# A change to a kernel

A Trainium2 kernel in Tile. Each change is traced through the code before it is run; then its result is given, and at the end why.

## The inputs

From the reference program:

~~~python
D_MODEL = 1024
BATCH = 1
SEQ = 256
DEPTH = 2
N_A_LAYERS = DEPTH // 2
N_B_LAYERS = DEPTH - N_A_LAYERS
MLSTM_HEADS = 4
MLSTM_INNER = 2 * D_MODEL
MLSTM_HEAD_DIM = MLSTM_INNER // MLSTM_HEADS
CONV_WIDTH = 4
MLSTM_CHUNK = 128
ATTN_HEADS = 16
ATTN_HEAD_DIM = D_MODEL // ATTN_HEADS
MOBA_BLOCK = 256
MOBA_TOPK = 3
MOBA_QCHUNK = 32
N_EXPERTS = 16
N_GROUPS = 4
EXPERTS_PER_GROUP = N_EXPERTS // N_GROUPS
MOE_TOPK = 2
D_FF_EXPERT = 512
MOE_ROW_BLOCK = 256
DEEPNORM_ALPHA = (2.0 * DEPTH) ** 0.25
DEEPNORM_BETA = (8.0 * DEPTH) ** -0.25
LN_EPS = 1e-5
N_MOD_PER_LAYER = 6
kernel_name = 'hybrid_mlstm_moba_groupmoe'
~~~

The reference program's inputs, by name, type and shape:

~~~text
x: float32 [1, 256, 1024]
c: float32 [1, 1024]
w_ada: float32 [1024, 14336]
b_ada: float32 [14336]
ln_g: float32 [2, 2, 1024]
ln_b: float32 [2, 2, 1024]
a_w_in: float32 [1, 1024, 4096]
a_conv_w: float32 [1, 4, 2048]
a_conv_b: float32 [1, 2048]
a_wq: float32 [1, 4, 512, 512]
a_wk: float32 [1, 4, 512, 512]
a_wv: float32 [1, 4, 512, 512]
a_w_if: float32 [1, 2048, 8]
a_b_if: float32 [1, 8]
a_gn_g: float32 [1, 2048]
a_skip: float32 [1, 2048]
a_w_out: float32 [1, 2048, 1024]
b_w_kv: float32 [1024, 2048]
b_wq: float32 [1, 1024, 1024]
b_wo: float32 [1, 1024, 1024]
moe_w_router: float32 [1024, 16]
moe_b_router: float32 [16]
moe_w_gate: float32 [2, 16, 1024, 512]
moe_w_up: float32 [2, 16, 1024, 512]
moe_w_down: float32 [2, 16, 512, 1024]
~~~

## The kernel

This version passes the check below. Parts that the changes do not touch are left out, as marked.

~~~python
from collections import deque
from contextlib import ExitStack
import numpy as np
import concourse.bass as bass
import concourse.tile as tile
from concourse import mybir
F32 = mybir.dt.float32
F32R = mybir.dt.float32r
BF16 = mybir.dt.bfloat16
I32 = mybir.dt.int32
AF = mybir.ActivationFunctionType
OP = mybir.AluOpType
AX = mybir.AxisListType
PSUM = bass.MemoryType.PSUM
P = 128
D = 1024
S = 256
NT = S // P
KD = D // P
DI = 2048
KI = DI // P
NH = 4
DH = DI // NH
AH = 16
E = 16
NG = 4
F = 512
SLOTS = 64
ALPHA = (2.0 * 2) ** 0.25
EPS = 1e-5
RING = 10
RING2 = 7
RATE = (1.0, 1.2, 1.2)
ON_PE = ()
AHEAD = 100
POOL_LO = 2
QZ = 3
BACC = dict(dynamic_dma_scratch_size=1024)
BIG = 1e30
PC = {}
_o = 0
for _n, _w in (("c", KD), ("bada", 112), ("lng", 32), ("lnb", 32), ("cb", KI), ("gn", KI), ("skip", KI),
               ("cw", 4 * KI), ("wif", KI * 8), ("wr", KD * E), ("bif", 2), ("br", E)):
    PC[_n] = (_o, _w)
    _o += _w
NPC = _o
CS = {}
_o = 0
for _n, _w in (("ident", P), ("hide", S), ("dist", 384), ("before", P), ("iota", SLOTS), ("idx", E), ("sel4", 32), ("self", 12), ("selr", E)):
    CS[_n] = (_o, _w)
    _o += _w
NCS = _o
def constants():
    a = np.zeros((P, NCS), np.float32)
    p = np.arange(P)[:, None]
    f = np.arange(P)[None, :]
    def put(name, v):
        o, w = CS[name]
        a[:, o:o + w] = v
    put("ident", np.eye(P))
    tri = np.where(p <= f, 0.0, BIG)
    put("hide", np.concatenate([tri, np.zeros((P, P))], 1))
    dd = (p - f).astype(np.float64)
    put("dist", np.concatenate([np.where(dd >= 0, dd, BIG), dd + P, np.where(dd >= 0, dd, BIG)], 1))
    put("before", (p < f))
    put("iota", np.arange(SLOTS)[None, :])
    put("idx", np.arange(E)[None, :])
    put("sel4", (p % 32 == 0))
    m = np.zeros((P, 12))
    for g in range(4):
        for j in range(4):
            m[32 * g + j, j] = 1
            m[32 * g + 4 + j, 4 + j] = 1
    put("self", m)
    m = np.zeros((P, E))
    for g in range(4):
        for j in range(E):
            m[32 * g + j, j] = 1
    put("selr", m)
    return a
def body(tc, **aps):
    with ExitStack() as ctx:
        _body(ctx, tc, **aps)
def _body(ctx, tc, x, w_ada, a_w_in, a_wq, a_wk, a_wv, a_w_out, b_w_kv, b_wq, b_wo, moe_w_gate, moe_w_up,
          moe_w_down, pc, rows, cst, out):
    nc = tc.nc
    V, A, G, T = nc.vector, nc.scalar, nc.gpsimd, nc.tensor
    keep = ctx.enter_context(tc.tile_pool(name="keep", bufs=1))
    small = ctx.enter_context(tc.tile_pool(name="small", bufs=2))
    ring = ctx.enter_context(tc.tile_pool(name="ring", bufs=RING))
    psA = ctx.enter_context(tc.tile_pool(name="psA", bufs=4, space=PSUM))
    psB = ctx.enter_context(tc.tile_pool(name="psB", bufs=4, space=PSUM))
    def bankA(name):
        return psA.tile([P, 512], F32, tag="A", name=name)
    def bankB(name):
        return psB.tile([P, 512], F32, tag="B", name=name)
    cs = keep.tile([P, NCS], F32, name="cs")
    pk = keep.tile([P, NPC], F32, name="pk")
    xt = keep.tile([P, NT, D], F32, name="xt")
    rw = keep.tile([P, P], F32, name="rw")
    G.memset(rw, 0.0)
    A.dma_start(pk[:, 0:KD], pc[:, 0:KD])
    A.dma_start(cs[:, 0:P], cst[:, 0:P])
    for q in range(4):
        A.dma_start(xt[:, :, 256 * q:256 * q + 256], x[:, 256 * q:256 * q + 256].rearrange("(t p) d -> p t d", p=P))
        if q == 0:
            A.dma_start(pk[:, KD:], pc[:, KD:])
    def C(name):
        o, w = CS[name]
        return cs[:, o:o + w]
    def K(name):
        o, w = PC[name]
        return pk[:, o:o + w]
    ident = C("ident")
    more = []
    work = []
    count = [0]
    def piece(name, src):
        count[0] += 1
        q = RING2 / (RING + RING2)
        pool = more[0] if more and int(count[0] * q) != int((count[0] - 1) * q) else ring
        t = pool.tile([P, 2048], F32, tag="w", name=name)
        v = t.rearrange("p (a b) -> p a b", b=src.shape[1])
        nc.sync.dma_start(v, src.rearrange("(k p) n -> p k n", p=P))
        return v
    def cols(w, j, name):
        v = [piece(f"{name}_{i}", w[512 * i:512 * i + 512, 512 * j:512 * j + 512]) for i in range(2)]
        return lambda k: v[k // 4][:, k % 4, :]
    turn = [0]
    def split(pool, src, name, n=512):
        hi = pool.tile([P, n], F32R, tag="whi", name=f"{name}h")
        lo = pool.tile([P, n], F32R, tag="wlo", name=f"{name}l")
        turn[0] += 1
        A.copy(hi, src)
        (G if turn[0] % POOL_LO == 0 else V).tensor_tensor(lo, src, hi.bitcast(F32), op=OP.subtract)
        return hi, lo
    def split_at(tile_, src):
        A.copy(tile_[:, 0, :], src)
        V.tensor_tensor(tile_[:, 1, :], src, tile_[:, 0, :].bitcast(F32), op=OP.subtract)
        return tile_[:, 0, :], tile_[:, 1, :]
    def split_to(hi, lo, src):
        A.copy(hi, src)
        V.tensor_tensor(lo, src, hi.bitcast(F32), op=OP.subtract)
    def mm3(ps, l, r, start, stop):
        T.matmul(ps, l[0], r[0], start=start, stop=False, skip_group_check=True)
        T.matmul(ps, l[0], r[1], start=False, stop=False, skip_group_check=True)
        T.matmul(ps, l[1], r[0], start=False, stop=stop, skip_group_check=True)
    def dense_cm(pool, w, ks, act, banks, name, part=None):
        for i, k in enumerate(ks):
            if part is not None and i not in part:
                continue
            pump()
            with tc.high_priority(AHEAD):
                hi, lo = split(pool, w(k), f"{name}{k}")
            h, l = act(i)
            for c in range(4):
                o = banks[c // 2][:, 256 * (c % 2):256 * (c % 2) + 256]
                mm3(o, (hi[:, P * c:P * c + P], lo[:, P * c:P * c + P]), (h, l), i == 0 and c % 2 == 0, i == len(ks) - 1)
    def dense_tm(pool, w, ks, act, banks, name):
        for i, k in enumerate(ks):
            pump()
            with tc.high_priority(AHEAD):
                wp = split(pool, w(k), f"{name}{k}")
            for t in range(NT):
                mm3(banks[t], act(i, t), wp, i == 0, i == len(ks) - 1)
    mod = keep.tile([P, 14, KD], F32, name="mod")
    coef = keep.tile([P, 8, KD], F32, name="coef")
    csil = keep.tile([P, KD], F32, name="csil")
    epsc = keep.tile([P, 1], F32, name="epsc")
    ones = keep.tile([P, 32], F32, name="ones")
# ... lines 171 to 174 left out
    before = keep.tile([P, P], BF16, name="before")
    onesq = keep.tile([P, P], BF16, name="onesq")
    G.memset(onesq, 1.0)
    def is_gate(j):
        return j < 12 and j % 3 == 2
    def ada_columns(j, hf, mr):
        pt = bankB(f"adat{j}_{hf}")
        q = slice(64 * hf, 64 * hf + 64)
        for b in range(2):
            T.transpose(pt[:, 64 * b:64 * b + 64], mr[q, P * b:P * b + P], ident[q, q])
        k = 4 * hf
        V.tensor_tensor(mod[:, j, k:k + 4].rearrange("p (g b) -> p b g", b=2),
                        pt[:, 0:P].rearrange("p (b g z) -> p b g z", b=2, g=2)[:, :, :, 0],
                        K("bada")[:, 8 * j + k:8 * j + k + 4].rearrange("p (g b) -> p b g", b=2), op=OP.add)
    def ada_load(j, hf, i):
        return piece(f"ada{j}_{hf}_{i}", w_ada[512 * i:512 * i + 512, D * j + 512 * hf:D * j + 512 * hf + 512])
    def ada_sum(j, hf, red, accs):
# ... lines 192 to 200 left out
        if not is_gate(j):
            mr = small.tile([P, 256], F32, tag="cv", name=f"mr{j}_{hf}")
        elif hf == 0:
            mr = gaterow[j] = keep.tile([P, 256], F32, tag=f"mr{j % 2}", name=f"mr{j}")
# ... lines 205 to 209 left out
    def ada_columns(j, hf, mr):
        pt = bankB(f"adat{j}_{hf}")
        q = slice(64 * hf, 64 * hf + 64)
        for b in range(2):
            T.transpose(pt[:, 64 * b:64 * b + 64], mr[q, P * b:P * b + P], ident[q, q])
        k = 4 * hf
        V.tensor_tensor(mod[:, j, k:k + 4].rearrange("p (g b) -> p b g", b=2),
                        pt[:, 0:P].rearrange("p (b g z) -> p b g z", b=2, g=2)[:, :, :, 0],
                        K("bada")[:, 8 * j + k:8 * j + k + 4].rearrange("p (g b) -> p b g", b=2), op=OP.add)
    def ada_end(j, hf, red, accs, delay):
        mr = ada_sum(j, hf, red, accs)
        for _ in range(delay):
            yield 0
        if not is_gate(j):
            ada_columns(j, hf, mr)
    def ada_steps(j, hf, nacc=1, delay=8):
        acc = [work[0].tile([P, 512], F32, tag="adacc", name=f"adacc{j}_{hf}_{i}") for i in range(nacc)]
# ... lines 227 to 237 left out
        for _ in range(delay):
            yield 0
        yield from ada_end(j, hf, ones, acc, delay // 4)
    def ada_pe(j, hf, delay=2):
# ... lines 242 to 247 left out
        pr = work[0].tile([P, 512], F32, tag="adacc", name=f"adapr{j}_{hf}")
        A.copy(pr, ps)
        yield 8
        for _ in range(delay):
            yield 0
        yield from ada_end(j, hf, C("sel4"), [pr], delay)
    def run_all(g):
        for _ in g:
            pass
# ... lines 257 to 259 left out
    def step(g):
        try:
            return next(g)
        except StopIteration:
            return None
    def pump():
        for g in list(tail):
            if step(g) is None:
                tail.remove(g)
        rate[1] = min(rate[1] + rate[0], 4.0)
        while todo and rate[1] >= 1:
            r = step(todo[0])
            if r:
                rate[1] -= r
            else:
                tail.append(todo.popleft())
    def ada_all():
        for q in (tail, todo):
            while q:
                run_all(q.popleft())
    def queue(js, r):
        rate[0] = r
        todo.extend((ada_pe if j in ON_PE else ada_steps)(j, hf) for j in js for hf in range(2))
    def gate_rows(j):
        gt = keep.tile([P, D], F32, tag="gate", name=f"gate{j}")
        for h in range(2):
            pg = bankB(f"adag{j}_{h}")
            for g in range(2):
                q = 2 * h + g
                T.matmul(pg[:, 256 * g:256 * g + 256], ident[:, 32 * q:32 * q + 1].to_broadcast([P, P]), gaterow[j],
                         start=True, stop=True)
            A.activation(gt[:, 512 * h:512 * h + 512], pg, AF.Identity, bias=ones[:, 0:1])
        return gt
    def coefs(i, ln, jsh, ks=slice(0, KD)):
        sc = coef[:, 2 * i, :]
        sh = coef[:, 2 * i + 1, :]
        V.tensor_scalar(sc[:, ks], mod[:, jsh + 1, ks], 1.0, None, op0=OP.add)
        if ln is None:
            V.tensor_copy(sh[:, ks], mod[:, jsh, ks])
        else:
            V.tensor_tensor(sh, sc, K("lnb")[:, 8 * ln:8 * ln + 8], op=OP.mult)
            V.tensor_tensor(sh, sh, mod[:, jsh, :], op=OP.add)
            V.tensor_tensor(sc, sc, K("lng")[:, 8 * ln:8 * ln + 8], op=OP.mult)
        return sc, sh
    def ln_rows(ln, pool, tag, scale):
        t = pool.tile([P, 2, D], F32, tag=tag, name=f"lnrow{ln}")
        for q in range(2):
            for h in range(2):
                pg = bankB(f"lnps{ln}_{q}_{h}")
                for z in range(4):
                    r = 32 * q + 8 * ln + 4 * h + z
                    T.matmul(pg[:, P * z:P * z + P], ident[:, r:r + 1].to_broadcast([P, P]), rw, start=True, stop=True)
                A.activation(t[:, q, 512 * h:512 * h + 512], pg, AF.Copy, scale=scale)
        return t
    def modulated(src, emit, name, k2s=range(KD // 2)):
        for k2 in k2s:
            pt = bankB(f"{name}{k2}")
            for kk in range(2):
                k = 2 * k2 + kk
                for t in range(NT):
                    T.transpose(pt[:, 256 * kk + P * t:256 * kk + P * t + P], src[:, t, P * k:P * k + P], ident)
            for kk in range(2):
                emit(2 * k2 + kk, pt[:, 256 * kk:256 * kk + 256], k2 % 2)
    def affine(dst, ps, sc, sh, k, odd):
        if odd:
            V.tensor_scalar(dst, ps, sc[:, k:k + 1], sh[:, k:k + 1], op0=OP.mult, op1=OP.add)
        else:
            A.activation(dst, ps, AF.Identity, bias=sh[:, k:k + 1], scale=sc[:, k:k + 1])
    def affine_split(hi, lo, sc, sh, nm):
        def emit(k, ps, odd):
            t = small.tile([P, S], F32, tag="cv", name=f"{nm}{k}")
            affine(t, ps, sc, sh, k, odd)
            split_to(hi[:, k, :], lo[:, k, :], t)
        return emit
    def rstd_of(dst, var):
        A.activation(dst, var, AF.Sqrt, bias=epsc)
        V.reciprocal(dst, dst)
    def add_gated(t, h, y, gate, name):
        c = slice(512 * h, 512 * h + 512)
        tmp = small.tile([P, 512], F32, tag="lntmp", name=f"lntmp{name}{t}{h}")
        V.tensor_tensor(tmp, y, gate[:, c], op=OP.mult)
        V.tensor_tensor(xt[:, t, c], xt[:, t, c], tmp, op=OP.add)
    def ln_stats(t, y, gate, name):
        st = small.tile([P, 2, 6], F32, tag="lnst", name=f"lnst{name}{t}")
        mv = small.tile([P, 2], F32, tag="lnmv", name=f"lnmv{name}{t}")
        rs = small.tile([P, 1], F32, tag="lnrs", name=f"lnrs{name}{t}")
        for h in range(2):
            if y is not None:
                add_gated(t, h, y[h], gate, name)
            V.bn_stats(st[:, h, :], xt[:, t, 512 * h:512 * h + 512])
        V.bn_aggr(mv, st)
        rstd_of(rs, mv[:, 1:2])
        return mv[:, 0:1], rs
    def normalise(t, st, on_act=False):
        if on_act:
            nb = small.tile([P, 1], F32, tag="lnnb", name=f"lnnb{count[0]}_{t}")
            V.scalar_tensor_tensor(nb, st[0], -1.0, st[1], op0=OP.mult, op1=OP.mult)
            A.activation(xt[:, t, :], xt[:, t, :], AF.Identity, bias=nb, scale=st[1])
            return
        V.tensor_scalar(xt[:, t, :], xt[:, t, :], st[0], st[1], op0=OP.subtract, op1=OP.mult)
    def ln_affine(row):
        for t in range(NT):
            G.tensor_tensor(xt[:, t, :], xt[:, t, :], row[:, 0, :], op=OP.mult)
            G.tensor_tensor(xt[:, t, :], xt[:, t, :], row[:, 1, :], op=OP.add)
    actx = ExitStack()
    pa = actx.enter_context(tc.tile_pool(name="pa", bufs=1))
    work.append(actx.enter_context(tc.tile_pool(name="worka", bufs=2)))
    ph = pa.tile([P, KD, S], F32R, name="hh")
    pl_ = pa.tile([P, KD, S], F32R, name="hl")
    xc = pa.tile([P, KI, S], F32, name="xc")
    vall = pa.tile([P, NH, NT, DH], F32, tag="vall", name="vall")
    sT = pa.tile([P, NH, 384], F32, name="sT")
    wif = pa.tile([P, KI, 32], F32, name="wif")
    G.memset(wif, 0.0)
    G.tensor_copy(wif[:, :, 0:8], K("wif").rearrange("p (k j) -> p k j", j=8))
    wsp = actx.enter_context(tc.tile_pool(name="wsp", bufs=5))
    hide = C("hide")
    cw = K("cw").rearrange("p (j k) -> p j k", j=4)
    win = {}
    banks = [[(bankA, bankB)[h // 2](f"xm{h}_{i}") for i in range(2)] for h in range(3)]
    hact = lambda k: (ph[:, k, :], pl_[:, k, :])
    def xm_dense(h, w, banks, part):
        dense_cm(wsp, w, range(KD), hact, banks, f"win{h}_", part)
    sc, sh = coef[:, 0, :], mod[:, 0, :]
    def start_ada(q):
        ps = bankB(f"adas{q}")
        for m in (1, 0):
            w = piece(f"ada{m}_{q}", w_ada[:, D * m + 256 * q:D * m + 256 * q + 256])
            acc = work[0].tile([P, 2, 256], F32, tag="adacc", name=f"adacc{m}_{q}")
# ... lines 389 to 396 left out
        mr = small.tile([P, 256], F32, tag="cv", name=f"mrs{q}")
# ... lines 398 to 406 left out
    def start_loads(q):
# ... lines 408 to 415 left out
        if q == 1:
            A.dma_start(cs[:, P:], cst[:, P:])
            A.dma_start(rw[0:96, :], rows)
            G.tensor_copy(before, C("before"))
    def start_dense(q, hs=range(3)):
        for h in hs:
            xm_dense(h, lambda k: win[h, k], banks[h], range(2 * q, 2 * q + 2))
# ... lines 423 to 430 left out
    def xm_part(h, banks=None):
# ... lines 432 to 434 left out
        xm = pa.tile([P, 4, 3 + S], F32, tag="xm", name=f"xm{h}")
# ... lines 436 to 438 left out
        mh = pa.tile([P, 4, S], F32R, tag="mh", name=f"mh{h}")
        ml = pa.tile([P, 4, S], F32R, tag="ml", name=f"ml{h}")
        split_to(mh, ml, xm[:, :, 3:3 + S])
        cv = pa.tile([P, 4, S], F32, tag="q", name=f"cv{h}")
# ... lines 443 to 446 left out
                    V.tensor_scalar(cv[:, c, :], xm[:, c, 0:S], cw[:, 0, n:n + 1], K("cb")[:, n:n + 1], op0=OP.mult, op1=OP.add)
# ... lines 448 to 450 left out
        ch = pa.tile([P, 4, S], F32R, tag="ch", name=f"ch{h}")
        cl = pa.tile([P, 4, S], F32R, tag="cl", name=f"cl{h}")
        split_to(ch, cl, xc[:, 4 * h:4 * h + 4, :])
        return mh, ml, ch, cl
    def qkv_part(h, parts):
# ... lines 456 to 461 left out
        qT = pa.tile([P, 4, S], F32, tag="q", name=f"qT{h}")
        kT = pa.tile([P, 4, S], F32, tag="k", name=f"kT{h}")
# ... lines 464 to 475 left out
    def gates_part():
# ... lines 477 to 480 left out
        sif = pa.tile([P, S], F32, name="sif")
# ... lines 482 to 485 left out
        r1 = [small.tile([NH, 2, S], F32, tag="lntmp", name=f"grow{i}") for i in range(2)]
        gi, gf, ge, gu = [r1[i // 2][:, i % 2, :] for i in range(4)]
        gl, gd = [small.tile([NH, S], F32, tag="cv", name=f"growa{i}") for i in range(2)]
        gb, gz = [work[0].tile([NH, 384], F32, tag="arg", name=f"growb{i}")[:, 0:S] for i in range(2)]
        gg, gm = ge, gu
        V.tensor_scalar(gi, pg2[0:NH, 0:S], K("bif")[0:NH, 0:1], None, op0=OP.add)
        V.tensor_scalar(gf, pg2[0:NH, S:2 * S], K("bif")[0:NH, 1:2], None, op0=OP.add)
        V.scalar_tensor_tensor(ge, gf, -1.0, gf, op0=OP.mult, op1=OP.min)
        A.activation(ge, ge, AF.Exp)
        V.tensor_scalar(gu, ge, 1.0, None, op0=OP.add)
        A.activation(gl, gu, AF.Ln)
        V.tensor_scalar(gd, gu, -1.0, None, op0=OP.add)
        V.tensor_tensor(gd, ge, gd, op=OP.subtract)
        V.reciprocal(gu, gu)
        V.tensor_tensor(gd, gd, gu, op=OP.mult)
        V.tensor_tensor(gl, gl, gd, op=OP.add)
        V.scalar_tensor_tensor(gf, gf, 0.0, gl, op0=OP.min, op1=OP.subtract)
        G.memset(gz, 0.0)
        V.tensor_tensor_scan(gb, gf, gz, 0.0, op0=OP.add, op1=OP.add)
        V.tensor_tensor(gg, gi, gb, op=OP.subtract)
        gM = pa.tile([P, S], F32, name="gM")
# ... lines 507 to 509 left out
        A.activation(gm, gm, AF.Exp, scale=-1.0)
        pcol = bankB("pgcol")
        for t in range(NT):
            T.transpose(pcol[:, 8 * t:8 * t + 4], gg[:, P * t:P * t + P], ident[0:NH, 0:NH])
            T.transpose(pcol[:, 8 * t + 4:8 * t + 8], gm[:, P * t:P * t + P], ident[0:NH, 0:NH])
        gcol = pa.tile([P, NT, 8], F32, name="gcol")
        V.tensor_copy(gcol, pcol[:, 0:16].rearrange("p (t j) -> p t j", t=2))
        return gM, gcol
    def decay_part(h, gM, gcol):
        pm = bankB(f"pm{h}")
        T.matmul(pm[:, 0:S], ident[:, h:h + 1].to_broadcast([P, P]), gM, start=True, stop=True)
        arg = work[0].tile([P, 384], F32, tag="arg", name=f"arg{h}")
        V.scalar_tensor_tensor(arg[:, 0:S], pm[:, 0:S], gcol[:, 0, h:h + 1], hide, op0=OP.subtract, op1=OP.max)
        V.scalar_tensor_tensor(arg[:, S:384], pm[:, P:S], gcol[:, 1, h:h + 1], hide[:, 0:P], op0=OP.subtract, op1=OP.max)
        A.activation(arg, arg, AF.Exp, scale=-1.0)
        V.tensor_tensor(sT[:, h, :], sT[:, h, :], arg, op=OP.mult)
    start_dense(3, range(1))
# ... lines 527 to 536 left out
    def z_dense(h, part):
        if h not in zs:
            zs[h] = cols(a_w_in, 4 + h, f"wz{h}"), [(bankA if h < 2 else bankB)(f"z{h}_{i}") for i in range(2)]
        dense_cm(wsp, zs[h][0], range(KD), hact, zs[h][1], f"wz{h}_", part)
    def z_out(h):
        sz = pa.tile([P, 4, S], F32, tag=("q", "k")[h % 2], name=f"sz{h}")
        for i in range(2):
            A.activation(sz[:, 2 * i:2 * i + 2, :], zs[h][1][i].rearrange("p (a b) -> p a b", a=2), AF.Silu)
        return sz
    def z_part(h):
        z_dense(h, range(KD))
        return z_out(h)
# ... lines 549 to 556 left out
    dr = small.tile([P, S], F32, tag="cv", name="denrow")
# ... lines 558 to 561 left out
    den = pa.tile([P, NT, NH], F32, name="den")
    pdv = pdt[:, 0:S].rearrange("p (t h z) -> p t h z", t=NT, h=NH)[:, :, :, 0]
    V.scalar_tensor_tensor(den, pdv, -1.0, gcol[:, :, 4:8], op0=OP.mult, op1=OP.max)
    V.tensor_tensor(den, den, pdv, op=OP.max)
    V.reciprocal(den, den)
    den2 = pa.tile([P, NT, NH], F32, name="den2")
    V.tensor_tensor(den2, den, den, op=OP.mult)
    def num_part(h):
# ... lines 570 to 576 left out
        mv = small.tile([P, NT, 2], F32, tag="gnmv", name=f"gnmv{h}")
        for t in range(NT):
            st = small.tile([P, 6], F32, tag="gnst", name=f"gnst{h}_{t}")
            V.bn_stats(st, nums[t])
            V.bn_aggr(mv[:, t, :], st)
        sg = small.tile([P, NT], F32, tag="sg", name=f"sg{h}")
# ... lines 583 to 585 left out
        hn = pa.tile([P, NT, DH], F32, tag="ch", name=f"hn{h}")
        nb = small.tile([P, NT], F32, tag="gnnb", name=f"gnnb{h}")
# ... lines 588 to 591 left out
    def act_part(h, hn):
        ah = pa.tile([P, 4, S], F32R, tag=("mh", "cl")[h % 2], name=f"ah{h}")
        al = pa.tile([P, 4, S], F32R, tag=("ml", "xm")[h % 2], name=f"al{h}")
        for c2 in range(2):
# ... lines 596 to 600 left out
            for c in range(2):
                n = 4 * h + 2 * c2 + c
                u = small.tile([P, S], F32, tag="cv", name=f"u{n}")
                A.activation(u, pt[:, 256 * c:256 * c + 256], AF.Copy, scale=K("gn")[:, n:n + 1])
                V.scalar_tensor_tensor(u, xc[:, n, :], K("skip")[:, n:n + 1], u, op0=OP.mult, op1=OP.add)
# ... lines 606 to 608 left out
    def wout_load(h):
        return [piece(f"wout{h}_{hf}", a_w_out[512 * h:512 * h + 512, 512 * hf:512 * hf + 512]) for hf in range(2)]
    def wout_part(h, w, ahl):
        ws = {}
        late = pa.tile([P, 4, 2, 512], F32R, tag="vall", name="wlate") if h == 3 else None
# ... lines 614 to 638 left out
        gate = wout_part(h, w, ahl)
# ... lines 640 to 643 left out
    def moe(layer, y, gate1, last):
        ln0 = 2 * layer
        jm = 6 * layer + 3
        with ExitStack() as mc:
            more.append(mc.enter_context(tc.tile_pool(name=f"ring2{layer}", bufs=RING2)))
            mc.callback(more.clear)
            pm = mc.enter_context(tc.tile_pool(name=f"pm{layer}", bufs=1))
            p2 = mc.enter_context(tc.tile_pool(name=f"pmd{layer}", bufs=2))
            sc, sh = coefs(1, ln0, jm)
            wr = pm.tile([P, KD, 32], F32, name=f"wr{layer}")
            G.memset(wr, 0.0)
            wk = K("wr").rearrange("p (k e) -> p k e", e=E)
            V.tensor_tensor(wr[:, :, 0:E], wk, sc.unsqueeze(2).to_broadcast([P, KD, E]), op=OP.mult)
            pl = bankB(f"pl{layer}")
            for k in range(KD):
                T.matmul(pl[:, 0:NT * E].rearrange("p (t e) -> p t e", t=NT), sh[:, k:k + 1].to_broadcast([P, P]),
                         wk[:, k, :].unsqueeze(1).to_broadcast([P, NT, E]), start=(k == 0), stop=False, skip_group_check=True)
            xT = p2.tile([P, NT, KD, P], F32, tag="xe", name=f"xT{layer}")
            xh = pm.tile([P, NT, D], F32R, name=f"xh{layer}")
            xl = pm.tile([P, NT, D], F32R, name=f"xl{layer}")
            for t in range(NT):
# ... lines 665 to 675 left out
                lr = small.tile([P, P], F32, tag="cv", name=f"lr{layer}_{t}")
# ... lines 677 to 681 left out
            def sm(nm, shape, dt=F32):
                return pm.tile([P] + shape, dt, name=f"{nm}_{layer}")
            def bc(t, n):
                return t.unsqueeze(len(t.shape)).to_broadcast(list(t.shape) + [n])
# ... lines 686 to 694 left out
                V.scalar_tensor_tensor(ss[:, t, :], pe[:, t, :], s2[:, t:t + 1], K("br"), op0=OP.mult, op1=OP.add)
            def losses(dst, s):
                for d, ge, lt in ((1, 0, 1), (2, 2, 2), (3, 1, 0)):
                    V.tensor_tensor(dst[:, :, d:4, ge], s[:, :, 0:4 - d], s[:, :, d:4], op=OP.is_ge)
                    V.tensor_tensor(dst[:, :, 0:4 - d, lt], s[:, :, 0:4 - d], s[:, :, d:4], op=OP.is_lt)
# ... lines 700 to 726 left out
            W = sm("W", [NT, E])
# ... lines 728 to 733 left out
            def onehot(q):
                oh = ohs[q] = p2.tile([P, NT, 4, SLOTS], F32R, tag="oh", name=f"onehot{layer}_{q}")
                for t in range(NT):
                    V.tensor_tensor(oh[:, t], bc(pos[:, t, 4 * q:4 * q + 4], SLOTS),
                                    C("iota").unsqueeze(1).to_broadcast([P, 4, SLOTS]), op=OP.is_equal)
# ... lines 739 to 743 left out
            W2 = sm("W2", [NT, E])
            V.scalar_tensor_tensor(W2, pos, float(SLOTS), W, op0=OP.is_ge, op1=OP.mult)
            ohT = {}
            wsl = sm("wsl", [E // 2])
            def slots(t, e, n):
                return ohs[e // 4][:, t, e % 4:e % 4 + n, :].rearrange("p e s -> p (e s)")
            def gather(q):
                xe = p2.tile([P, KD, 256], F32, tag="xe", name=f"xe{layer}_{q}")
                for k2 in range(KD // 2):
                    ps = bankB(f"ga{layer}_{q}_{k2}")
                    for kk in range(2):
                        k = 2 * k2 + kk
                        n = 0
                        for t in range(NT):
                            for src in (xh, xl):
                                T.matmul(ps[:, 256 * kk:256 * kk + 256], src[:, t, P * k:P * k + P], slots(t, 4 * q, 4),
                                         start=(n == 0), stop=(n == 3))
                                n += 1
                    for kk in range(2):
                        k = 2 * k2 + kk
                        affine(xe[:, k, :], ps[:, 256 * kk:256 * kk + 256], sc, sh, k, k2 % 2)
                return xe
            def slots_T(b):
                pt = bankB(f"oT{layer}_{b}")
                for t in range(NT):
                    T.transpose(pt[:, P * t:P * t + P], slots(t, 2 * b, 2).bitcast(F32), ident)
                for t in range(NT):
                    T.matmul(pt[:, 256:256 + E], slots(t, 2 * b, 2).bitcast(F32), W[:, t, :], start=(t == 0), stop=(t == NT - 1))
                ohT[b] = p2.tile([P, S], F32R, tag="ohT", name=f"ohT{layer}_{b}")
                V.tensor_copy(ohT[b], pt[:, 0:S])
                for z in range(2):
                    V.tensor_copy(wsl[64 * z:64 * z + 64, b:b + 1], pt[64 * z:64 * z + 64, 256 + 2 * b + z:257 + 2 * b + z])
            def expert_loads(b, ws, n):
                for i in range(len(ws), n):
                    e, z = 2 * b + i % 2, (i // 2) % 2
                    if i < 8:
                        w = (moe_w_gate, moe_w_up)[i // 4]
                        ws.append(piece(f"w{layer}_{b}_{i}", w[layer, e, 512 * z:512 * z + 512, :]))
                    else:
                        ws.append(piece(f"w{layer}_{b}_{i}", moe_w_down[layer, e, :, 512 * z:512 * z + 512]))
                return ws
            def experts(b, xe, ws, between=None):
                pg = bankA(f"pg{layer}_{b}")
                pu = bankA(f"pu{layer}_{b}")
                for ps, w2 in ((pg, ws[0:4]), (pu, ws[4:8])):
                    for k in range(KD):
                        for z in range(2):
                            T.matmul(ps[64 * z:64 * z + 64, :], xe[:, k, P * (b % 2) + 64 * z:P * (b % 2) + 64 * z + 64],
                                     w2[2 * (k // 4) + z][:, k % 4, :], start=(k == 0), stop=(k == KD - 1))
                    if between is not None and ps is pg:
                        between()
                a = p2.tile([P, F], F32, tag="a", name=f"a{layer}_{b}")
                A.activation(a, pg, AF.Silu)
                V.tensor_tensor(a, a, pu, op=OP.mult)
                pt = bankB(f"aT{layer}_{b}")
                for k in range(4):
                    T.transpose(pt[:, P * k:P * k + P], a[:, P * k:P * k + P], ident)
                aT = p2.tile([P, 4, P], F32, tag="aT", name=f"aT{layer}_{b}")
                A.copy(aT, pt.rearrange("p (k s) -> p k s", k=4))
                for h in range(2):
                    c = slice(512 * h, 512 * h + 512)
                    py = bankA(f"py{layer}_{b}_{h}")
                    for k in range(4):
                        for z in range(2):
                            T.matmul(py[64 * z:64 * z + 64, :], aT[:, k, 64 * z:64 * z + 64],
                                     ws[8 + 2 * h + z][:, k, :], start=(k == 0), stop=(k == 3))
                    yh = p2.tile([P, 512], F32R, tag="yh", name=f"yh{layer}_{b}_{h}")
                    yl = p2.tile([P, 512], F32R, tag="yl", name=f"yl{layer}_{b}_{h}")
                    A.activation(yh, py, AF.Copy, scale=wsl[:, b:b + 1])
                    V.scalar_tensor_tensor(yl, py, wsl[:, b:b + 1], yh.bitcast(F32), op0=OP.mult, op1=OP.subtract)
                    for t in range(NT):
                        po = bankB(f"po{layer}_{b}_{t}{h}")
                        T.matmul(po, ohT[b][:, P * t:P * t + P], yh, start=True, stop=False)
                        T.matmul(po, ohT[b][:, P * t:P * t + P], yl, start=False, stop=True)
                        add_gated(t, h, po, gate, f"e{layer}_{b}_")
            def overflow():
                with tc.tile_pool(name=f"ov{layer}", bufs=1) as po_:
                    h2 = p2.tile([P, KD, S], F32, tag="xe", name=f"oh2_{layer}")
                    for t in range(NT):
                        for h in range(2):
                            c = slice(512 * h, 512 * h + 512)
                            tmp = small.tile([P, 512], F32, tag="lntmp", name=f"oxh{layer}_{t}{h}")
                            V.tensor_tensor(tmp, xh[:, t, c].bitcast(F32), xl[:, t, c].bitcast(F32), op=OP.add)
                            pt = bankB(f"oxT{layer}_{t}{h}")
                            for k in range(4):
                                T.transpose(pt[:, P * k:P * k + P], tmp[:, P * k:P * k + P], ident)
                            for k in range(4):
                                affine(h2[:, 4 * h + k, P * t:P * t + P], pt[:, P * k:P * k + P], sc, sh, 4 * h + k, 1)
                    cnt = po_.tile([P, 1], F32, name=f"ocnt{layer}")
                    V.memset(cnt, 0.0)
                    with tc.For_i(0, E, 1) as e:
                        sel = po_.tile([P, E], F32, name=f"osel{layer}")
                        wc = po_.tile([P, NT], F32, name=f"owc{layer}")
                        V.tensor_scalar(sel, C("idx"), cnt, None, op0=OP.is_equal)
                        V.tensor_scalar(cnt, cnt, 1.0, None, op0=OP.add)
                        for t in range(NT):
                            s2 = po_.tile([P, E], F32, name=f"os2{layer}_{t}")
                            V.tensor_tensor(s2, W2[:, t, :], sel, op=OP.mult)
                            V.tensor_reduce(wc[:, t:t + 1], s2, axis=AX.X, op=OP.add)
                        for t in range(NT):
                            pg = bankA(f"opg{layer}_{t}")
                            pu = bankA(f"opu{layer}_{t}")
                            for ps, w in ((pg, moe_w_gate), (pu, moe_w_up)):
                                for k in range(KD):
                                    wt = small.tile([P, 512], F32, tag="lntmp", name=f"ow{layer}")
                                    nc.sync.dma_start(wt, w[layer, bass.ds(e, 1), P * k:P * k + P, :].rearrange("a p n -> p (a n)"))
                                    T.matmul(ps, h2[:, k, P * t:P * t + P], wt, start=(k == 0), stop=(k == KD - 1))
                            a = p2.tile([P, F], F32, tag="a", name=f"oa{layer}_{t}")
                            A.activation(a, pg, AF.Silu)
                            V.tensor_tensor(a, a, pu, op=OP.mult)
                            pt = bankB(f"oaT{layer}_{t}")
                            for k in range(4):
                                T.transpose(pt[:, P * k:P * k + P], a[:, P * k:P * k + P], ident)
                            aT = p2.tile([P, 4, P], F32, tag="aT", name=f"oaT{layer}_{t}s")
                            V.tensor_copy(aT, pt.rearrange("p (k s) -> p k s", k=4))
                            for h in range(2):
                                py = bankA(f"opy{layer}_{t}{h}")
                                for k in range(4):
                                    wt = small.tile([P, 512], F32, tag="lntmp", name=f"ow{layer}")
                                    nc.sync.dma_start(wt, moe_w_down[layer, bass.ds(e, 1), P * k:P * k + P,
                                                                     512 * h:512 * h + 512].rearrange("a p n -> p (a n)"))
                                    T.matmul(py, aT[:, k, :], wt, start=(k == 0), stop=(k == 3))
                                c = slice(512 * h, 512 * h + 512)
                                tmp = small.tile([P, 512], F32, tag="lntmp", name=f"oy{layer}_{t}{h}")
                                V.scalar_tensor_tensor(tmp, py, wc[:, t:t + 1], gate[:, c], op0=OP.mult, op1=OP.mult)
                                V.tensor_tensor(xt[:, t, c], xt[:, t, c], tmp, op=OP.add)
            ws = expert_loads(0, [], 12)
            xe = gather(0)
            gate = None
            def between():
                nonlocal gate
                slots_T(0)
                ln_affine(ln_rows(ln0, p2, "xe", ALPHA))
                gate = gate_rows(jm + 2)
            for b in range(E // 2):
                experts(b, xe, ws, None if b else between)
                if b + 1 < E // 2:
                    ws = expert_loads(b + 1, [], min(RING, 12) if b == 4 else 12)
                    if b % 2:
                        onehot((b + 1) // 2)
                        xe = gather((b + 1) // 2)
                    slots_T(b + 1)
                if b == 4:
                    n = nc.values_load(mxi[0:1, 0:1], min_val=0, max_val=S)
                    with tc.If(n > SLOTS):
                        overflow()
                    expert_loads(b + 1, ws, 12)
            if last:
                row = ln_rows(ln0 + 1, p2, "xe", 1.0)
            for t in range(NT):
                st = ln_stats(t, None, None, f"n{layer}")
                if last:
                    V.scalar_tensor_tensor(xt[:, t, :], xt[:, t, :], st[0], row[:, 0, :], op0=OP.subtract, op1=OP.mult)
                    V.scalar_tensor_tensor(xt[:, t, :], xt[:, t, :], st[1], row[:, 1, :], op0=OP.mult, op1=OP.add)
                    nc.sync.dma_start(out[P * t:P * t + P, :], xt[:, t, :])
                else:
                    normalise(t, st)
    moe(0, yA, gate, False)
    bctx = ExitStack()
    pb = bctx.enter_context(tc.tile_pool(name="pb", bufs=1))
    work[0] = bctx.enter_context(tc.tile_pool(name="workb", bufs=2))
    pb3 = bctx.enter_context(tc.tile_pool(name="pb3", bufs=3))
    wsp = bctx.enter_context(tc.tile_pool(name="wspb", bufs=4))
    kh = pb.tile([P, KD, S], F32R, tag="kh", name="kh")
    kl = pb.tile([P, KD, S], F32R, tag="kl", name="kl")
    qh = pb.tile([P, KD, S], F32R, name="qh")
    ql = pb.tile([P, KD, S], F32R, name="ql")
# ... lines 911 to 913 left out
    kT = pb.tile([P, KD, S], F32, name="bkT")
    vv = pb.tile([P, NT, D], F32, name="bv")
    qzs = [pb.tile([P, 2, 2, S], F32, name=f"qz{i}") for i in range(QZ)]
# ... lines 917 to 919 left out
    dist = C("dist")
    def k_part(i):
        w = cols(b_w_kv, i, f"wk_{i}")
        banks = [bankA(f"bk{i}_{c}") for c in range(2)]
        dense_cm(wsp, w, range(KD), lambda k: (kh[:, k, :], kl[:, k, :]), banks, f"bk{i}_")
        for c in range(2):
            A.copy(kT[:, 4 * i + 2 * c:4 * i + 2 * c + 2, :], banks[c].rearrange("p (a b) -> p a b", a=2))
    def v_part(i):
        w = cols(b_w_kv, 2 + i, f"wv_{i}")
        banks = [bankA(f"bv{i}_{t}") for t in range(NT)]
        dense_tm(wsp, w, range(KD), lambda k, t: (kh[:, k, P * t:P * t + P], kl[:, k, P * t:P * t + P]), banks, f"bv{i}_")
        for t in range(NT):
            A.copy(vv[:, t, 512 * i:512 * i + 512], banks[t])
    def q_part(i):
        w = cols(b_wq, i, f"wq_{i}")
        banks = [bankA(f"bq{i}_{c}") for c in range(2)]
        dense_cm(wsp, w, range(KD), lambda k: (qh[:, k, :], ql[:, k, :]), banks, f"bq{i}_")
        for c2 in range(2):
            pv = banks[c2].rearrange("p (a b) -> p a b", a=2)
            qz = qzs[(2 * i + c2) % QZ]
            V.tensor_scalar(qz[0:64, 0], pv[0:64], 0.125, None, op0=OP.mult)
            V.tensor_scalar(qz[64:128, 1], pv[64:128], 0.125, None, op0=OP.mult)
    def scores(e):
        qz = qzs[(e // 2) % QZ]
        sb = pb3.tile([P, 2, 384], F32, tag="sb", name=f"sb{e}")
# ... lines 945 to 950 left out
        mx = small.tile([P, NT, 2], F32, tag="mx", name=f"mx{e}")
        sm_ = small.tile([P, NT, 2], F32, tag="smx", name=f"smx{e}")
# ... lines 953 to 961 left out
    def attend(e, sb):
        po = bankA(f"bo{e}")
        for par in range(2):
# ... lines 965 to 968 left out
            pT = pb3.tile([P, 384], F32, tag="pT", name=f"bpT{h}")
# ... lines 970 to 978 left out
    oh_ = pb.tile([P, KD, S], F32R, tag="oh", name="oh_")
    ol_ = pb.tile([P, KD, S], F32R, name="ol_")
# ... lines 981 to 1004 left out
    def wo_mm(t, hf, k, wp):
        mm3(yB[t][hf], (oh_[:, k, P * t:P * t + P], ol_[:, k, P * t:P * t + P]), wp, k == 0, k == KD - 1)
# ... lines 1007 to 1013 left out
    late = [pb.tile([P, 2, 2, 512], F32R, tag=n, name=f"{n}_wo") for n in ("kh", "kl")]
# ... lines 1015 to 1019 left out
    gate = gate_rows(8)
# ... lines 1021 to 1026 left out
_BIG = ['x', 'w_ada', 'a_w_in', 'a_wq', 'a_wk', 'a_wv', 'a_w_out', 'b_w_kv', 'b_wq', 'b_wo', 'moe_w_gate', 'moe_w_up',
        'moe_w_down']
_OUT = (S, D)
# ... lines 1030 to 1046 left out
def kernel(**inputs):
# ... lines 1048 to 1052 left out
    for n, a in arr.items():
        feeds[f"in_{n}_dram"] = a
        args[n] = nc.dram_tensor(f"in_{n}_dram", a.shape, mybir.dt.from_np(a.dtype), kind="ExternalInput").ap()
    args["out"] = nc.dram_tensor("out_0_dram", _OUT, F32, kind="ExternalOutput").ap()
# ... lines 1057 to 1061 left out
~~~

## The check

Each version is built for the chip and then run in the instruction-level simulator with its race detector on. The run must end, and the outputs must be finite and agree with the reference within bounds. A version can fail by a data race, a semaphore race, a deadlock, NaN or inf, wrong values, a read of memory that it has not written, or a refusal by the build. The simulator fills memory that was never written with NaN and refuses most reads of bytes that still belong to an earlier tile. Tile gives a tile its slot at its first write; tiles of one tag take their slots in the order in which the code first writes them, while other ready work may be reordered; a deadlock over slots is found when the kernel is built.

## Change 1, to the kernel above

~~~diff
--- before.py
+++ after.py
@@ -29,33 +29,35 @@
 ALPHA = (2.0 * 2) ** 0.25
 EPS = 1e-5
 RING = 10
-RING2 = 7
+RING2 = 9
 RATE = (1.0, 1.2, 1.2)
 ON_PE = ()
 AHEAD = 100
 POOL_LO = 2
 QZ = 3
+AT = 3
 BACC = dict(dynamic_dma_scratch_size=1024)
 BIG = 1e30
-PC = {}
-_o = 0
-for _n, _w in (("c", KD), ("bada", 112), ("lng", 32), ("lnb", 32), ("cb", KI), ("gn", KI), ("skip", KI),
-               ("cw", 4 * KI), ("wif", KI * 8), ("wr", KD * E), ("bif", 2), ("br", E)):
-    PC[_n] = (_o, _w)
-    _o += _w
-NPC = _o
-CS = {}
-_o = 0
-for _n, _w in (("ident", P), ("hide", S), ("dist", 384), ("before", P), ("iota", SLOTS), ("idx", E), ("sel4", 32), ("self", 12), ("selr", E)):
-    CS[_n] = (_o, _w)
-    _o += _w
-NCS = _o
+def _columns(groups):
+    at, span, o = {}, [], 0
+    for g, names in enumerate(groups):
+        o0 = o
+        for n, w in names:
+            at[n] = (g, o - o0, w)
+            o += w
+        span.append((o0, o - o0))
+    return at, span, o
+PC, PC_SPAN, NPC = _columns(((("c", KD), ("bada", 112), ("lng", 32), ("lnb", 32), ("wr", KD * E), ("br", E)),
+                             (("cb", KI), ("gn", KI), ("skip", KI), ("cw", 4 * KI), ("wif", KI * 8), ("bif", 2))))
+CS, CS_SPAN, NCS = _columns(((("ident", P), ("iota", SLOTS), ("idx", E), ("sel4", 32), ("selr", E)),
+                             (("hide", S), ("before", P), ("self", 12)), (("dist", 384),)))
 def constants():
     a = np.zeros((P, NCS), np.float32)
     p = np.arange(P)[:, None]
     f = np.arange(P)[None, :]
     def put(name, v):
-        o, w = CS[name]
+        g, o, w = CS[name]
+        o += CS_SPAN[g][0]
         a[:, o:o + w] = v
     put("ident", np.eye(P))
     tri = np.where(p <= f, 0.0, BIG)
@@ -94,23 +96,27 @@
         return psA.tile([P, 512], F32, tag="A", name=name)
     def bankB(name):
         return psB.tile([P, 512], F32, tag="B", name=name)
-    cs = keep.tile([P, NCS], F32, name="cs")
-    pk = keep.tile([P, NPC], F32, name="pk")
+    cs = {0: keep.tile([P, CS_SPAN[0][1]], F32, name="cs")}
+    pk = {0: keep.tile([P, PC_SPAN[0][1]], F32, name="pk")}
     xt = keep.tile([P, NT, D], F32, name="xt")
     rw = keep.tile([P, P], F32, name="rw")
     G.memset(rw, 0.0)
-    A.dma_start(pk[:, 0:KD], pc[:, 0:KD])
-    A.dma_start(cs[:, 0:P], cst[:, 0:P])
+    A.dma_start(pk[0][:, 0:KD], pc[:, 0:KD])
+    A.dma_start(cs[0][:, 0:P], cst[:, 0:P])
     for q in range(4):
         A.dma_start(xt[:, :, 256 * q:256 * q + 256], x[:, 256 * q:256 * q + 256].rearrange("(t p) d -> p t d", p=P))
         if q == 0:
-            A.dma_start(pk[:, KD:], pc[:, KD:])
+            A.dma_start(pk[0][:, KD:], pc[:, KD:PC_SPAN[0][1]])
     def C(name):
-        o, w = CS[name]
-        return cs[:, o:o + w]
+        g, o, w = CS[name]
+        return cs[g][:, o:o + w]
     def K(name):
-        o, w = PC[name]
-        return pk[:, o:o + w]
+        g, o, w = PC[name]
+        return pk[g][:, o:o + w]
+    def load_group(pool, tiles, spans, src, g):
+        o, w = spans[g]
+        tiles[g] = pool.tile([P, w], F32, name=f"group{len(tiles)}_{w}")
+        A.dma_start(tiles[g], src[:, o:o + w])
     ident = C("ident")
     more = []
     work = []
@@ -305,12 +311,14 @@
         t = pool.tile([P, 2, D], F32, tag=tag, name=f"lnrow{ln}")
         for q in range(2):
             for h in range(2):
-                pg = bankB(f"lnps{ln}_{q}_{h}")
-                for z in range(4):
-                    r = 32 * q + 8 * ln + 4 * h + z
-                    T.matmul(pg[:, P * z:P * z + P], ident[:, r:r + 1].to_broadcast([P, P]), rw, start=True, stop=True)
-                A.activation(t[:, q, 512 * h:512 * h + 512], pg, AF.Copy, scale=scale)
+                A.activation(t[:, q, 512 * h:512 * h + 512], ln_bank(ln, q, h, bankB), AF.Copy, scale=scale)
         return t
+    def ln_bank(ln, q, h, bank):
+        pg = bank(f"lnps{ln}_{q}_{h}")
+        for z in range(4):
+            r = 32 * q + 8 * ln + 4 * h + z
+            T.matmul(pg[:, P * z:P * z + P], ident[:, r:r + 1].to_broadcast([P, P]), rw, start=True, stop=True)
+        return pg
     def modulated(src, emit, name, k2s=range(KD // 2)):
         for k2 in k2s:
             pt = bankB(f"{name}{k2}")
@@ -369,11 +377,11 @@
     xc = pa.tile([P, KI, S], F32, name="xc")
     vall = pa.tile([P, NH, NT, DH], F32, tag="vall", name="vall")
     sT = pa.tile([P, NH, 384], F32, name="sT")
+    load_group(pa, pk, PC_SPAN, pc, 1)
     wif = pa.tile([P, KI, 32], F32, name="wif")
     G.memset(wif, 0.0)
     G.tensor_copy(wif[:, :, 0:8], K("wif").rearrange("p (k j) -> p k j", j=8))
     wsp = actx.enter_context(tc.tile_pool(name="wsp", bufs=5))
-    hide = C("hide")
     cw = K("cw").rearrange("p (j k) -> p j k", j=4)
     win = {}
     banks = [[(bankA, bankB)[h // 2](f"xm{h}_{i}") for i in range(2)] for h in range(3)]
@@ -414,7 +422,8 @@
             for k in range(4):
                 win[2, 2 * q + k] = v[:, k, :]
         if q == 1:
-            A.dma_start(cs[:, P:], cst[:, P:])
+            A.dma_start(cs[0][:, P:], cst[:, P:CS_SPAN[0][1]])
+            load_group(pa, cs, CS_SPAN, cst, 1)
             A.dma_start(rw[0:96, :], rows)
             G.tensor_copy(before, C("before"))
     def start_dense(q, hs=range(3)):
@@ -516,6 +525,7 @@
         V.tensor_copy(gcol, pcol[:, 0:16].rearrange("p (t j) -> p t j", t=2))
         return gM, gcol
     def decay_part(h, gM, gcol):
+        hide = C("hide")
         pm = bankB(f"pm{h}")
         T.matmul(pm[:, 0:S], ident[:, h:h + 1].to_broadcast([P, P]), gM, start=True, stop=True)
         arg = work[0].tile([P, 384], F32, tag="arg", name=f"arg{h}")
@@ -658,7 +668,7 @@
             for k in range(KD):
                 T.matmul(pl[:, 0:NT * E].rearrange("p (t e) -> p t e", t=NT), sh[:, k:k + 1].to_broadcast([P, P]),
                          wk[:, k, :].unsqueeze(1).to_broadcast([P, NT, E]), start=(k == 0), stop=False, skip_group_check=True)
-            xT = p2.tile([P, NT, KD, P], F32, tag="xe", name=f"xT{layer}")
+            xT = pm.tile([P, NT, KD, P], F32, tag="xe", name=f"xT{layer}")
             xh = pm.tile([P, NT, D], F32R, name=f"xh{layer}")
             xl = pm.tile([P, NT, D], F32R, name=f"xl{layer}")
             for t in range(NT):
@@ -748,7 +758,7 @@
             def slots(t, e, n):
                 return ohs[e // 4][:, t, e % 4:e % 4 + n, :].rearrange("p e s -> p (e s)")
             def gather(q):
-                xe = p2.tile([P, KD, 256], F32, tag="xe", name=f"xe{layer}_{q}")
+                xe = pm.tile([P, KD, 256], F32, tag="xe", name=f"xe{layer}_{q}")
                 for k2 in range(KD // 2):
                     ps = bankB(f"ga{layer}_{q}_{k2}")
                     for kk in range(2):
@@ -792,13 +802,13 @@
                                      w2[2 * (k // 4) + z][:, k % 4, :], start=(k == 0), stop=(k == KD - 1))
                     if between is not None and ps is pg:
                         between()
-                a = p2.tile([P, F], F32, tag="a", name=f"a{layer}_{b}")
+                a = pm.tile([P, F], F32, tag="a", name=f"a{layer}_{b}")
                 A.activation(a, pg, AF.Silu)
                 V.tensor_tensor(a, a, pu, op=OP.mult)
                 pt = bankB(f"aT{layer}_{b}")
                 for k in range(4):
                     T.transpose(pt[:, P * k:P * k + P], a[:, P * k:P * k + P], ident)
-                aT = p2.tile([P, 4, P], F32, tag="aT", name=f"aT{layer}_{b}")
+                aT = pm.tile([P, 4, P], F32, tag="aT", name=f"aT{layer}_{b}")
                 A.copy(aT, pt.rearrange("p (k s) -> p k s", k=4))
                 for h in range(2):
                     c = slice(512 * h, 512 * h + 512)
@@ -818,7 +828,7 @@
                         add_gated(t, h, po, gate, f"e{layer}_{b}_")
             def overflow():
                 with tc.tile_pool(name=f"ov{layer}", bufs=1) as po_:
-                    h2 = p2.tile([P, KD, S], F32, tag="xe", name=f"oh2_{layer}")
+                    h2 = pm.tile([P, KD, S], F32, tag="xe", name=f"oh2_{layer}")
                     for t in range(NT):
                         for h in range(2):
                             c = slice(512 * h, 512 * h + 512)
@@ -848,13 +858,13 @@
                                     wt = small.tile([P, 512], F32, tag="lntmp", name=f"ow{layer}")
                                     nc.sync.dma_start(wt, w[layer, bass.ds(e, 1), P * k:P * k + P, :].rearrange("a p n -> p (a n)"))
                                     T.matmul(ps, h2[:, k, P * t:P * t + P], wt, start=(k == 0), stop=(k == KD - 1))
-                            a = p2.tile([P, F], F32, tag="a", name=f"oa{layer}_{t}")
+                            a = pm.tile([P, F], F32, tag="a", name=f"oa{layer}_{t}")
                             A.activation(a, pg, AF.Silu)
                             V.tensor_tensor(a, a, pu, op=OP.mult)
                             pt = bankB(f"oaT{layer}_{t}")
                             for k in range(4):
                                 T.transpose(pt[:, P * k:P * k + P], a[:, P * k:P * k + P], ident)
-                            aT = p2.tile([P, 4, P], F32, tag="aT", name=f"oaT{layer}_{t}s")
+                            aT = pm.tile([P, 4, P], F32, tag="aT", name=f"oaT{layer}_{t}s")
                             V.tensor_copy(aT, pt.rearrange("p (k s) -> p k s", k=4))
                             for h in range(2):
                                 py = bankA(f"opy{layer}_{t}{h}")
@@ -869,32 +879,42 @@
                                 V.tensor_tensor(xt[:, t, c], xt[:, t, c], tmp, op=OP.add)
             ws = expert_loads(0, [], 12)
             xe = gather(0)
-            gate = None
+            gate, ws2 = None, []
             def between():
                 nonlocal gate
                 slots_T(0)
-                ln_affine(ln_rows(ln0, p2, "xe", ALPHA))
+                for h in range(2):
+                    for q, (a, b) in enumerate(((OP.mult, OP.mult), (OP.mult, OP.add))):
+                        pg = ln_bank(ln0, q, h, bankB)
+                        for t in range(NT):
+                            x_ = xt[:, t, 512 * h:512 * h + 512]
+                            V.scalar_tensor_tensor(x_, (x_, pg)[q], ALPHA, (pg, x_)[q], op0=a, op1=b)
                 gate = gate_rows(jm + 2)
             for b in range(E // 2):
                 experts(b, xe, ws, None if b else between)
-                if b + 1 < E // 2:
-                    ws = expert_loads(b + 1, [], min(RING, 12) if b == 4 else 12)
-                    if b % 2:
-                        onehot((b + 1) // 2)
-                        xe = gather((b + 1) // 2)
-                    slots_T(b + 1)
-                if b == 4:
+                if b + 1 == E // 2:
+                    break
+                ws, ws2 = expert_loads(b + 1, ws2, 12), []
+                if b == AT:
+                    ws2 = expert_loads(b + 2, [], RING + RING2 - 13)
                     n = nc.values_load(mxi[0:1, 0:1], min_val=0, max_val=S)
                     with tc.If(n > SLOTS):
                         overflow()
-                    expert_loads(b + 1, ws, 12)
+                if b % 2:
+                    onehot((b + 1) // 2)
+                    xe = gather((b + 1) // 2)
+                slots_T(b + 1)
             if last:
-                row = ln_rows(ln0 + 1, p2, "xe", 1.0)
+                row = [[ln_bank(ln0 + 1, q, h, bankA) for h in range(2)] for q in range(2)]
             for t in range(NT):
                 st = ln_stats(t, None, None, f"n{layer}")
                 if last:
-                    V.scalar_tensor_tensor(xt[:, t, :], xt[:, t, :], st[0], row[:, 0, :], op0=OP.subtract, op1=OP.mult)
-                    V.scalar_tensor_tensor(xt[:, t, :], xt[:, t, :], st[1], row[:, 1, :], op0=OP.mult, op1=OP.add)
+                    for h in range(2):
+                        c = slice(512 * h, 512 * h + 512)
+                        V.scalar_tensor_tensor(xt[:, t, c], xt[:, t, c], st[0], row[0][h], op0=OP.subtract, op1=OP.mult)
+                    for h in range(2):
+                        c = slice(512 * h, 512 * h + 512)
+                        V.scalar_tensor_tensor(xt[:, t, c], xt[:, t, c], st[1], row[1][h], op0=OP.mult, op1=OP.add)
                     nc.sync.dma_start(out[P * t:P * t + P, :], xt[:, t, :])
                 else:
                     normalise(t, st)
@@ -917,6 +937,7 @@
     for z in qzs:
         G.memset(z[64:128, 0], 0.0)
         G.memset(z[0:64, 1], 0.0)
+    load_group(pb, cs, CS_SPAN, cst, 2)
     dist = C("dist")
     def k_part(i):
         w = cols(b_w_kv, i, f"wk_{i}")
~~~

### Trace

1. Hunks in order.
 - Constants: `RING2` 7 to 9, `AT = 3`; `PC` and `CS` become (group, offset, width).
 - `cs`, `pk` become dicts of tiles; group 0 stays in `keep`; `load_group` is new.
 - `ln_rows` is divided into itself and `ln_bank`.
 - `load_group(pa, pk, ..., 1)` comes before `wif`; `hide` moves into `decay_part`; cs group 1 loads at `q == 1`, cs group 2 in `pb`.
 - `xT`, `xe`, `h2` (tag `xe`) and `a`, `aT` move from `p2` (2 slots) to `pm` (1 slot).
 - `between` reads PSUM banks directly; the expert loop reorders loads, overflow and gather; the last norm reads four A banks.

2. Column arithmetic. PC group 0: 8+112+32+32+128+16 = 328. Group 1: 16+16+16+64+128+2 = 242, so `NPC` is 570. CS groups: 128+64+16+32+16 = 256; 256+128+12 = 396; 384; total 1036. `pk[0][:, KD:]` is 320 wide against `pc[:, 8:328]`; `cs[0][:, P:]` is 128 wide against `cst[:, 128:256]`. Shapes match. `constants` adds `CS_SPAN[g][0]` to the local offset, so each name sits where `load_group` reads it. The packing of `pc` is in left-out lines (`lay_out`, `kernel`); whether it follows the order of `PC` is not printed, and nothing is inferred from it.

3. Who writes each name before its first read? `K("wif")`, then `cw`, follow `load_group(pa, pk, PC_SPAN, pc, 1)`. `cb`, `bif`, `gn` and `skip` are read in `xm_part`, `gates_part` and `act_part`, all users of `pa`. `bada`, `lng`, `lnb`, `wr`, `br` are group 0. `C("before")` is copied directly after `load_group(pa, cs, CS_SPAN, cst, 1)`. `C("hide")` is now looked up in `decay_part`, called after the start loads. `iota`, `idx`, `sel4` and `selr` are group 0, loaded at the same point as the old `cs[:, P:]`. `dist` is looked up after group 2 is loaded. Every printed read has its writer.

4. Could the two `pa` groups share one slot? The names are `group1_242` and `group1_396`. Untagged tiles built through one expression, such as `qzs = [pb.tile(..., name=f"qz{i}") ...]` with bufs=1, are live together and depend on being told apart by name. The names here differ, so there are two slots.

5. Space in `moe`. Ring: +2 × 8192 = +16384 B. Tag `xe`: −8192. `a` and `aT`: −2048 each, −4096. Raw `keep` saving: (1036−256+570−328) × 4 = 4088. Raw sum is +8 B. With each tile padded to 32 B per partition: old cs 4144 becomes 4160, pk 2280 becomes 2304, together 6464; new 1024+1312 = 2336; saving 4128. Net −32 B. The peak does not grow with padding. In the A part, padded additions are 992+1600 = 2592 against 4128 saved; in the B part 1536 against 4128. Both shrink.

6. Single `xe` slot: does any tile need it while another is live? `xT` serves the routing before `gather(0)`. `xe0` is read by experts 0 and 1, then `gather(1)` follows `experts(1)`. `xe1` is read by experts 2 and 3. At b=3 the code runs `overflow()`, which writes `h2`, and only afterwards `gather(2)`. In the old order with b=4, `xe2` was still needed by expert 5; now `AT` is odd and the overflow precedes the gather. At b=5, `gather(3)` follows `experts(5)`. Each write waits only on earlier code.

7. `between` no longer takes an `xe` tile from `ln_rows`, which would have had to wait for `xe0`, still live there. The replacement uses only B banks, so that cycle does not arise.

8. `a` and `aT` with one slot: `a` of expert b+1 is written by the activation after the transposes of expert b, which come earlier on TensorE. `aT` is read by the py matmuls before the next copy. In the overflow, t=0 ends its reads before t=1 writes. No cycle.

9. Weight slots across the `If`. At b=3, 12 pieces for expert 4 and `RING + RING2 - 13` = 6 for expert 5 are loaded, 18 in all, with all readers after the `If`. With q = 9/19, 18 successive pieces put 8 or 9 in ring2: 18·9/19 = 8.53. Ring gets 10 or 9. Limits are 9 and 10. Could float rounding at a multiple of 19 break this? It delays a jump by one piece: a start just there gives at most 9, an end there gives 8 in place of 9. Both limits hold. The slots needed come from experts up to 3, all before the `If`.

10. List contents. b=0: `expert_loads(1, [], 12)`. b=3: ws has 12, ws2 holds i=0..5 of expert 5. b=4: `expert_loads(5, ws2, 12)` adds i=6..11, and ws2 resets; `slots_T(5)` needs onehot 2, made at b=3 after the overflow. b=7 breaks. The pieces beyond 19 wait on expert 4, whose twelve are already placed.

11. Arithmetic of `between`. q=0: (x·ALPHA)·g. q=1: in0 is pg, so pg·ALPHA + x. That equals the old ALPHA-scaled rows. All half/tile writes precede the first `add_gated` of the experts, which follows `between()`. Names `a, b` are local to `between`, so the loop's b survives. Routing copies `xh`, `xl` were taken earlier; `h2` uses those, not `xt`.

12. Operand rules. The Trainium skill's PSUM page allows a VectorE instruction at most one tensor input from PSUM. Each new instruction has one SBUF and one PSUM tensor; the scalars are an immediate or SBUF. All start at partition 0.

13. Banks. In `between`, each ln bank is released after two Vector reads; tag B has four. In the last norm, `row` holds all four A banks; the py banks are done, and `ln_stats(t, None, ...)` takes none. The four matmuls per bank each start and stop on disjoint columns, so no partial sum can be cleared. `row[0][h]` is the weight and `row[1][h]` the bias; the four half-steps equal the old two full ones.

14. Weighing. No fault found in printed lines. The remaining exposure is the left-out packing of `pc` and the tight space. The riskiest new access is `h2` in the single `xe` slot, closed by `if b == AT` standing before `xe = gather((b + 1) // 2)`. The forecast is a pass.

Verdict before the run: it passes the check (chance of passing: 86 in 100).

### Result

The version passed the check.

## Why change 1 passed

A near version deadlocked:

~~~text
DeadlockException: Deadlock detected!
Tile oh2_0_4350 (needed by I-4346, BassTileConditionalBlock from kernel.py::902) is waiting for a slot of tag 'xe' of pool 'pm0' (bufs=1); all of that tag's slots are held by xe0_2_4155.
Tile w0_6_7_4716 (needed by I-4717, InstDMACopy from kernel.py::129) is waiting for a slot of tag 'w' of pool 'ring' (bufs=10); all of that tag's slots are held by w0_5_0_4303, w0_5_10_4604, w0_5_2_4307, w0_5_4_4311, w0_5_6_4315, w0_5_8_4319, w0_6_0_4702, w0_6_2_4706, w0_6_4_4710, w0_6_5_4712.
[cut]
~~~

From that version to this one:

~~~diff
--- before.py
+++ after.py
@@ -36,4 +36,5 @@
 POOL_LO = 2
 QZ = 3
+AT = 3
 BACC = dict(dynamic_dma_scratch_size=1024)
 BIG = 1e30
@@ -879,5 +880,5 @@
             ws = expert_loads(0, [], 12)
             xe = gather(0)
-            gate = None
+            gate, ws2 = None, []
             def between():
                 nonlocal gate
@@ -892,15 +893,16 @@
             for b in range(E // 2):
                 experts(b, xe, ws, None if b else between)
-                if b + 1 < E // 2:
-                    ws = expert_loads(b + 1, [], min(RING, 12) if b == 4 else 12)
-                    if b % 2:
-                        onehot((b + 1) // 2)
-                        xe = gather((b + 1) // 2)
-                    slots_T(b + 1)
-                if b == 4:
+                if b + 1 == E // 2:
+                    break
+                ws, ws2 = expert_loads(b + 1, ws2, 12), []
+                if b == AT:
+                    ws2 = expert_loads(b + 2, [], RING + RING2 - 13)
                     n = nc.values_load(mxi[0:1, 0:1], min_val=0, max_val=S)
                     with tc.If(n > SLOTS):
                         overflow()
-                    expert_loads(b + 1, ws, 12)
+                if b % 2:
+                    onehot((b + 1) // 2)
+                    xe = gather((b + 1) // 2)
+                slots_T(b + 1)
             if last:
                 row = [[ln_bank(ln0 + 1, q, h, bankA) for h in range(2)] for q in range(2)]
~~~

The fragile place is tag `xe`, now in `pm` with bufs=1, where the overflow branch also needs a slot for `h2`. In the near version the conditional stood at `b == 4`. `gather(2)` had already run at b=3, and the tile `xe0_2` is read by trips 4 and 5, so it was still needed after the `If`. The block is scheduled as one unit. It waited for the slot of `xe0_2`, while trip 5, traced after the block, had to finish before that slot came free. The message names exactly this: `oh2_0` waits, `xe0_2` holds.

The ring line of the message is likely a consequence. Its ten holders are six pieces of trip 5 and four of trip 6, and the stalled trip 5 cannot free its own.

The passing version runs the conditional at `b == AT`, with AT = 3, before `xe = gather((b + 1) // 2)`. By then `xe0_1` has had its last reader, trip 3, and `xe0_2` is not yet written. The weights loaded ahead of the block are 12 + (10 + 9 - 13) = 18 pieces for 19 slots; by the ratio in `piece` they divide as 8 or 9 in the second ring and 10 or 9 in the first.

The rule comes from the message and the code: a block needing the only slot cannot precede the last reader of the tile holding it, unless that reader is ready work that may be reordered ahead of the block.

On a chip. No chip run of this version is shown, and a pass in the simulator leaves that open.

The trace in hindsight. The forecast was right. Step 6 decided it: it followed each `xe` tile to its last reader and saw that the old place of the `If`, b=4, leaves `xe2` needed by trip 5. The near version's message shows that very wait. Step 9 recounts correctly: 18 pieces, at most 9 and 10 per ring. Step 5's sums also hold: +8 B raw, -32 B padded.

Step 2 left the packing of `pc` open because `lay_out` and `kernel` are not printed; the pass settles that it agrees. Step 4 inferred separate slots from differing names; the pass supports this. Step 5's tight space is settled for the build.

To carry over. When a tag is cut to one slot, follow each of its tiles to its last reader and check that no conditional block needing the same tag stands between that tile's first write and that reader, even if the branch is rarely taken.
